# A change to a kernel

A Trainium2 kernel in raw Bass for eight cores. Each change is traced through the code before it is run; then its result is given, and at the end why.

## The inputs

From the reference program:

~~~python
D_MODEL = 1024
BATCH = 8
SEQ = 2048
DEPTH = 1
DEC_BATCH = 128
DEC_SEQ = 1
PAST_LEN = 16384
MIX = D_MODEL
POOL_WIDTH = MIX // 2
POOL_WINDOWS = (2, 4, 8, 16)
POOL_GROUPS = len(POOL_WINDOWS)
POOL_GROUP_W = POOL_WIDTH // POOL_GROUPS
POOL_HIST = max(POOL_WINDOWS) - 1
CONV_CH = MIX - POOL_WIDTH
CONV_K = 31
CONV_HIST = CONV_K - 1
IN_COLS = POOL_WIDTH + 2 * CONV_CH
N_MEM = 256
MEM_HEADS = 4
MEM_HEAD_DIM = D_MODEL // MEM_HEADS
D_FF = -(-8 * D_MODEL // (3 * 256)) * 256
EPS = 1e-6
def setup_inputs(seed: int = 0) -> dict:
    key = jax.random.key(seed)
    ks = jax.random.split(key, 32)
    f32 = jnp.float32
    def nrm(k, shape, scale=1.0):
        return jax.random.normal(k, shape, f32) * scale
    def gain(k, shape):
        return 1.0 + 0.05 * jax.random.normal(k, shape, f32)
    return {
        "x_prompt": nrm(ks[0], (BATCH, SEQ, D_MODEL)),
        "x_sample": nrm(ks[1], (DEC_BATCH, DEC_SEQ, D_MODEL)),
        "mem_prompt": nrm(ks[2], (BATCH, N_MEM, D_MODEL)),
        "state_pool": nrm(ks[3], (DEPTH, DEC_BATCH, POOL_HIST, POOL_WIDTH)),
        "state_conv": nrm(ks[4], (DEPTH, DEC_BATCH, CONV_HIST, CONV_CH), 0.5),
        "cache_mem_k": nrm(ks[5], (DEPTH, DEC_BATCH, N_MEM, MEM_HEADS, MEM_HEAD_DIM)),
        "cache_mem_v": nrm(ks[6], (DEPTH, DEC_BATCH, N_MEM, MEM_HEADS, MEM_HEAD_DIM)),
        "g_mix": gain(ks[7], (DEPTH, D_MODEL)),
        "w_in": nrm(ks[8], (DEPTH, D_MODEL, IN_COLS), D_MODEL ** -0.5),
        "pool_map_w": nrm(ks[9], (DEPTH, POOL_GROUPS, POOL_GROUP_W, POOL_GROUP_W), POOL_GROUP_W ** -0.5),
        "pool_map_b": nrm(ks[10], (DEPTH, POOL_WIDTH), 0.02),
        "pool_scale": gain(ks[11], (DEPTH, POOL_WIDTH)),
        "conv_dw_w": nrm(ks[12], (DEPTH, CONV_K, CONV_CH), CONV_K ** -0.5),
        "conv_dw_b": nrm(ks[13], (DEPTH, CONV_CH), 0.02),
        "conv_ln_g": gain(ks[14], (DEPTH, CONV_CH)),
        "conv_ln_b": nrm(ks[15], (DEPTH, CONV_CH), 0.02),
        "w_out": nrm(ks[16], (DEPTH, MIX, D_MODEL), MIX ** -0.5),
        "g_attn": gain(ks[17], (DEPTH, D_MODEL)),
        "g_mem": gain(ks[18], (DEPTH, D_MODEL)),
        "w_q": nrm(ks[19], (DEPTH, D_MODEL, D_MODEL), D_MODEL ** -0.5),
        "w_k": nrm(ks[20], (DEPTH, D_MODEL, D_MODEL), D_MODEL ** -0.5),
        "w_v": nrm(ks[21], (DEPTH, D_MODEL, D_MODEL), D_MODEL ** -0.5),
        "w_o": nrm(ks[22], (DEPTH, D_MODEL, D_MODEL), D_MODEL ** -0.5),
        "g_ffn": gain(ks[23], (DEPTH, D_MODEL)),
        "w_gate": nrm(ks[24], (DEPTH, D_MODEL, D_FF), D_MODEL ** -0.5),
        "w_up": nrm(ks[25], (DEPTH, D_MODEL, D_FF), D_MODEL ** -0.5),
        "w_down": nrm(ks[26], (DEPTH, D_FF, D_MODEL), D_FF ** -0.5),
        "g_final": gain(ks[27], (D_MODEL,)),
    }
~~~

## The kernel

This version passes the check below. Parts that the changes do not touch are left out, as marked.

~~~python
from contextlib import ExitStack
import numpy as np
import concourse.bass as bass
import concourse.mybir as mybir
from concourse.bass_utils import run_bass_kernel_spmd
F32 = mybir.dt.float32
BF16 = mybir.dt.bfloat16
AF = mybir.ActivationFunctionType
ALU = mybir.AluOpType
AX = mybir.AxisListType
D = 1024
SEQ = 2048
NS = 16
# ... lines 14 to 16 left out
POOL_W = (2, 4, 8, 16)
# ... lines 18 to 21 left out
QT = ((0, 1), (2,), (3,), (4,))
# ... lines 23 to 29 left out
C_GMIX, C_GATT, C_GFFN, C_GMEM, C_GFIN = 0, 8, 16, 24, 32
C_PB, C_PS, C_CB, C_LG, C_LB = 40, 44, 48, 52, 56
C_EPS, C_L16 = 60, 61
# ... lines 33 to 39 left out
STAGE = {e: s for s, es in {
    "sample_sums": ("win_sp", "win_s", "ect", "ect_sum", "cy_s"),
    "softmax_stats": ("mx", "nb", "rc", "mx_s", "nb_s", "rc_s"),
    "norm_rstd": ("lnv", "rstd", "tln", "trs", "s_ln", "s_rstd"),
# ... lines 44 to 56 left out
    def up(self, name, *key, by=1):
        stage = STAGE.get(name, name)
        if stage not in self.sem:
            self.sem[stage] = self.es.enter_context(self.nc.semaphore(stage))
        self.count[stage] = self.count.get(stage, 0) + by
        self.value[(name,) + key] = self.sem[stage], self.count[stage]
        return self.sem[stage], by
    def dma(self, name, *key):
        return self.up(name, *key, by=16)
    def at(self, *key):
        return (None, 1) if self.counting else self.value[key]
# ... lines 68 to 75 left out
    def take(self, freed_by, skip=(), tag=None):
        while self.next in skip:
            self.next = (self.next + 1) % 8
        b = self.next
        self.next = (b + 1) % 8
        old = self.freed_by.get(b)
        self.freed_by[b] = freed_by
        self.of[tag or freed_by] = b
        return b, old
def hcol(t):
    return 16 if t == 4 else TILES[t][0]
def norm_cols(key):
    if key[0] == "mem":
        return 0, NMEM
    if key[0] == "n2":
        return ATT[key[1]], 512
    return TILES[key[1]]
NORMS = ([("n1", 0), ("n1", 1), ("n1", 2), ("n1", 3), ("mem", 0), ("n1", 4)] + [("n2", a) for a in range(4)]
         + [("n3", t) for t in FFN_TILES] + [("n4", t) for t in FFN_TILES])
NORM_BEFORE = {k: NORMS[i - 1] for i, k in enumerate(NORMS) if i}
FFN_STEPS = [(bk, t, j) for bk in range(NBK) for t in FFN_TILES for j in range(BLOCKS[bk][1])]
TILE_STEPS = [(bk, t) for bk in range(NBK) for t in FFN_TILES]
# ... lines 98 to 104 stand in the diff
    return t <= 2
def acc_of(key):
    return 1 if key == ("n4", 0) else 2 if key[0] == "mem" else 0
def acc_before(key):
    before = [k for k in NORMS[:NORMS.index(key)] if acc_of(k) == acc_of(key) and adder(k) != "sums"]
    return before[-1] if before else None
def p_slot(n):
    return n % 2 if n < 4 else (2, 0, 1)[(n - 4) % 3]
P_BEFORE = {n: max([i for i in range(n) if p_slot(i) == p_slot(n)], default=None) for n in range(NU)}
def build_program():
    nc = bass.Bass("TRN2", target_bir_lowering=False)
    def din(name, shape):
        return nc.dram_tensor(name, list(shape), F32, kind="ExternalInput").ap()
    def dout(name, shape):
        return nc.dram_tensor(name, list(shape), F32, kind="ExternalOutput").ap()
    x_d = din("x", [128, 8, NT])
    mem_d = din("mem", [128, 8, NMEM])
    sp_d = din("sp", [128, 4, 15, NS])
    sc_d = din("sc", [128, 4, 30, NS])
    ck_d = din("ck", [NS, 128, 8, NMEM])
    cv_d = din("cv", [NS, 128, 2, D])
    w_in_d = din("w_in", [128, 12, 8, 128])
# ... lines 127 to 143 left out
    with ExitStack() as es:
# ... lines 145 to 152 left out
        X = buf(0, 66048, F32, "p (k t) -> p k t", k=8)
        H = buf(66048, 33024, BF16, "p (k t) -> p k t", k=8)
        con = buf(99072, 1680, F32)
# ... lines 156 to 161 left out
        F = 103168
# ... lines 163 to 169 left out
        diag = buf(F + 79336, 8192, BF16, "p (g k j) -> p g k j", g=16, k=8)
# ... lines 171 to 175 left out
        mnt = H[:, 4:8, 1552:2064].rearrange("p i (j m) -> p i j m", j=2)
# ... lines 177 to 179 left out
        mem = buf(F + 32768, 8192, F32, "p (k m) -> p k m", k=8)
# ... lines 181 to 183 left out
        sq = buf(F + 102400, 4096, F32, "p (i x) -> p i x", i=2)
# ... lines 185 to 218 left out
        epsc = con[:, C_EPS:C_EPS + 1]
        def col(c, n=1):
            return con[:, c:c + n]
# ... lines 222 to 235 left out
        def tensor_program(e, S):
# ... lines 237 to 249 left out
            def norm_sum(key):
                n = norm_cols(key)[1]
                b = bank_for("lnv", *key)
                if adder(key) == "sums":
                    for k in range(8):
                        e.wait_ge(*S.at("sq", *key, k))
                        e.matmul(out=bank(b)[:, 0:n], lhsT=onesf, rhs=sq[:, k % 2, 0:n], start=(k == 0), stop=(k == 7)).then_inc(
                            *S.up("sums", *key, k))
                    return
                e.wait_ge(*S.at(adder(key), *key, 7))
                e.matmul(out=bank(b)[:, 0:n], lhsT=onesf, rhs=acc[acc_of(key)][:, 0:n], start=True, stop=True).then_inc(
                    *S.up("sum", *key))
# ... lines 262 to 269 left out
            def w_in_pair(t, j):
                n, h0 = TILES[t][1], hcol(t)
                rhs = [H[:, k, h0:h0 + n] for k in range(8)]
                if t == 0:
                    e.wait_ge(*S.at("w_in%d" % j))
                b = bank_for("glu", t, j)
                for k in range(8):
                    if j == 0:
                        e.wait_ge(*S.at("h", "n1", t, k))
                    i = e.matmul(out=bank(b)[:, 0:n], lhsT=w_in[:, 2 * j, k, :], rhs=rhs[k], start=(k == 0), stop=(k == 7))
                i.then_inc(*S.up("v_ps", t, j))
                b = bank_for("gr" if late(t) else "sig", t, j)
                group(bank(b)[:, 0:n], [(w_in[:, 2 * j + 1, k, :], rhs[k]) for k in range(8)]).then_inc(*S.up("g_ps", t, j))
# ... lines 283 to 302 left out
            def conv(q, cs=range(4)):
                for c in cs:
                    b = bank_for("cyv", QT[q][-1], c)
                    if q == 0 and c == 0:
                        e.wait_ge(*S.at("diag"))
                    e.wait_ge(*S.at("rc%d" % (c // 2), q, 3))
                    for k in range(8):
                        for h in range(4):
                            i = e.matmul(out=bank(b)[32 * h:32 * h + 32, :], lhsT=diag[:, 4 * c + h, k, :],
# ... lines 312 to 334 left out
            def memory_rows(js, w, name, ready):
                for j in js:
                    if j % 2 == 0 and name == "k":
                        e.wait_ge(*S.at("w_k%d" % (j // 2)))
                    if j == 0:
                        if name == "v":
                            e.wait_ge(*S.at(ready))
                        e.wait_ge(*S.at("h", "mem", 0, 7))
                    b = bank_for(name + "_st", j)
                    group(bank(b)[:, 0:256], [(w(k, j), mnt[:, k // 2, k % 2, :]) for k in range(8)]
# ... lines 345 to 415 left out
                vb = ring[:, (NS + k) % 3, :].rearrange("p (c n) -> p c n", c=2)
                for mc in range(2):
                    for h in range(4):
                        i = e.matmul(out=bank(7)[32 * h:32 * h + 16, 256:512], lhsT=pz[:, 2 * h + mc, 16 * k:16 * k + 16],
                                     rhs=vb[:, mc, h * 256:h * 256 + 256], start=(k == 0 and mc == 0),
                                     stop=(k == NS - 1 and mc == 1), skip_group_check=True)
                i.then_inc(*S.up("kv_used", NS + k))
            def sample_o_turn():
                b = bank_for("oT")
                e.wait_ge(*S.at("o_s"))
                for c in range(2):
                    i = e.transpose(out=bank16(b)[:, c, :], in_=o_s[:, c * 128:c * 128 + 128], identity=idb)
                i.then_inc(*S.up("to_ps"))
            def sample_out():
                b = bank_for("xs")
                e.wait_ge(*S.at("oT"))
                for d in range(8):
                    i = group(small(b)[:, d, :], [(w_o[:, i8, d * 128:(d + 1) * 128],
                                                   oT[:, i8 % 2, 32 * (i8 // 2):32 * (i8 // 2) + 16]) for i8 in range(8)])
                i.then_inc(*S.up("xs_ps"))
            e.wait_ge(*S.at("onesf"))
# ... lines 437 to 462 stand in the diff
            conv(1, (2, 3))
            w_out_part(0, range(8))
            w_out_part(1, range(8))
            ln_sums(2)
            norm_sum(("n1", 4))
            w_in_a(3)
            pool_map(1)
            w_in_pair(4, 0)
            w_in_pair(4, 1)
            conv(2)
            w_in_pair(4, 2)
            w_in_pair(4, 3)
            ln_sums(3)
            w_out_part(2, range(8))
            w_in_a(4)
            pool_map(2)
            b = bank_for("s_rstd")
            e.wait_ge(*S.at("s_acc"))
            e.matmul(out=bank(b)[:, 0:NS], lhsT=onesf, rhs=ss[:, 8, :], start=True, stop=True).then_inc(*S.up("s_sum"))
            conv(3)
            w_out_part(3, range(8))
# ... lines 484 to 496 left out
            for n in range(NU):
# ... lines 498 to 515 left out
                if n == 12:
                    norm_sum(("n3", 2))
# ... lines 518 to 543 left out
            for bk, (j0, nj) in enumerate(BLOCKS):
                for t in FFN_TILES:
                    for j in range(nj):
# ... lines 547 to 549 left out
                        if bk == 0 and t == 2 and j == 2:
                            norm_sum(("n3", 3))
# ... lines 552 to 554 left out
                        if bk == NBK - 1 and j == 0 and t in (4, 1, 0):
                            norm_sum(("n4", FFN_TILES[FFN_TILES.index(t) - 2]))
                        if j == 0 and pending:
                            down(*pending)
                        if bk == 0 and t == 3 and j == 1:
                            norm_sum(("n3", 4))
                        if bk == 0 and t == 4 and j == 0:
                            norm_sum(("n3", 1))
                        if bk == 0:
# ... lines 564 to 576 left out
                            if t == 1 and j == 2:
                                norm_sum(("n3", 0))
# ... lines 579 to 581 left out
            norm_sum(("n4", 1))
            norm_sum(("n4", 0))
        def scalar_program(e, S):
            def squares(key, k0, k1, ready):
                c0, n = norm_cols(key)
                src = mem if key[0] == "mem" else X
                for k in range(k0, k1):
                    if k == 0:
                        for r in ready:
                            e.wait_ge(*S.at(*r))
                    if k >= 2:
                        e.wait_ge(*S.at(adder(key), *key, k - 2 if adder(key) == "sums" else max(k - 2, 1)))
                    elif key in NORM_BEFORE:
                        e.wait_ge(*S.at(adder(NORM_BEFORE[key]), *NORM_BEFORE[key], 7))
                    e.activation(out=sq[:, k % 2, 0:n], in_=src[:, k, c0:c0 + n], func=AF.Square).then_inc(*S.up("sq", *key, k))
            def norm_rstd(key):
                n = norm_cols(key)[1]
                r, s = acc[acc_of(key)][:, 0:n], bank(B_("lnv", *key))[:, 0:n]
                if key[0] == "n1" and late(key[1]):
                    r = late_scale[key[1]]
                    if key[1] == 2:
                        s = s.rearrange("p (i x) -> p i x", i=2)
                if adder(key) == "sums":
                    e.wait_ge(*S.at("sums", *key, 7))
                else:
                    e.wait_ge(*S.at("sum", *key))
                e.activation(out=r, in_=s, func=AF.Ln, scale=1.0 / D, bias=epsc).then_inc(
                    *S.up("lnv", *key))
                e.wait_ge(*S.at("lnv", *key))
                e.activation(out=r, in_=r, func=AF.Exp, scale=-0.5).then_inc(*S.up("rstd", *key))
            def sigmoid(t, j):
                n = TILES[t][1]
                i = GATES.index((t, j))
                if late(t):
                    e.wait_ge(*S.at("gr", t, j))
                    e.activation(out=sg[:, i % 2, 0:n], in_=sg[:, i % 2, 0:n], func=AF.Sigmoid).then_inc(*S.up("sig", t, j))
                else:
                    e.wait_ge(*S.at("g_ps", t, j))
                    e.wait_ge(*S.at("glu", *GATES[i - 2]))
                    e.activation(out=sg[:, i % 2, 0:n], in_=bank(B_("sig", t, j))[:, 0:n], func=AF.Sigmoid).then_inc(
                        *S.up("sig", t, j))
            def a_copies(t):
                c0, n, o = PROMPT[t]
                for j in range(4):
                    e.wait_ge(*S.at("a_ps", t, j))
                    src = bank(B_("a_sb", t, j))
                    if j == 0:
                        e.wait_ge(*S.at("a_halo", Q_OF[t]))
                    e.activation(out=a[:, j, 15 + o:15 + o + n], in_=src[:, c0:c0 + n], func=AF.Copy).then_inc(
                        *S.up("a_sb", t, j))
            def conv_copy(q, cs=range(4)):
                for c in cs:
                    e.wait_ge(*S.at("conv_ps", q, c))
                    src = bank(B_("cyv", QT[q][-1], c))
# ... lines 636 to 638 left out
                    for t in QT[q]:
                        c0, n, o = PROMPT[t]
                        y0 = 264 * (t == 1) + c0
                        e.activation(out=H[:, 4 + c, hcol(t) + c0:hcol(t) + c0 + n], in_=src[:, o:o + n], func=AF.Identity,
                                     bias=col(C_CB + c))
                        e.activation(out=cy[:, c, y0:y0 + n], in_=src[:, o:o + n], func=AF.Identity, bias=col(C_CB + c)).then_inc(
# ... lines 645 to 649 left out
            def ln_squares(t):
                n, y0 = TILES[t][1], 264 * (t == 1)
                for c in range(4):
# ... lines 653 to 657 left out
                    e.activation(out=sqc[:, c, 0:n], in_=cy[:, c, y0:y0 + n], func=AF.Square).then_inc(*S.up("lsq", t, c))
# ... lines 659 to 684 left out
            def token_rstd(at):
                r = rs16[:, 4 * at:4 * at + 4]
                e.wait_ge(*S.at("tsum", at))
                e.activation(out=r, in_=bank(B_("tln", at))[:, 0:4], func=AF.Ln, scale=1.0 / D, bias=epsc).then_inc(
                    *S.up("tln", at))
                e.wait_ge(*S.at("tln", at))
                e.activation(out=r, in_=r, func=AF.Exp, scale=-0.5, bias=col(C_L16)).then_inc(*S.up("trs", at))
            def exps(n):
                e.wait_ge(*S.at("nb", n))
                if P_BEFORE[n] is not None:
                    e.wait_ge(*S.at("t_ps", P_BEFORE[n]))
                if n == 4:
                    e.wait_ge(*S.at("v_ps", 7))
                for h in range(4):
                    e.activation(out=pr[p_slot(n)][:, h * 256:(h + 1) * 256],
                                 in_=bank(B_("ex", n, h // 2 * 2 + 1))[:, (h % 2) * 256:(h % 2) * 256 + 256], func=AF.Exp,
                                 scale=rs16[:, n:n + 1], bias=stat[:, n % 3, 1, h:h + 1],
                                 accum_out=stat[:, n % 3, 2, h:h + 1]).then_inc(*S.up("ex", n, h))
            def turned(n):
                e.wait_ge(*S.at("t_ps", n))
                if n % 4 == 0 and n:
                    e.wait_ge(*S.at("av_ps", n // 4 - 1, 7))
# ... lines 707 to 720 stand in the diff
            norm_rstd(("n1", 2))
            sigmoid(2, 0)
            sigmoid(2, 1)
            squares(("n1", 3), 0, 4, [("x3a",)])
            sigmoid(2, 2)
            e.wait_ge(*S.at("x3b"))
            squares(("n1", 3), 4, 8, [])
            sigmoid(2, 3)
# ... lines 729 to 735 stand in the diff
            sigmoid(3, 0)
            ln_rstd(0)
# ... lines 738 to 743 stand in the diff
            conv_copy(1, (0, 1))
            mapped(0)
            mapped(1)
            conv_copy(1, (2, 3))
            ln_squares(2)
            squares(("n1", 4), 0, 8, [("x4",)])
            ln_rstd(2)
            norm_rstd(("n1", 4))
            a_copies(3)
            ln_silu(2)
            mapped(2)
            sigmoid(4, 0)
            sigmoid(4, 1)
            conv_copy(2)
            ln_squares(3)
            sigmoid(4, 2)
            sigmoid(4, 3)
            e.wait_ge(*S.at("xo", 0, 7))
            e.activation(out=ss[:, 0:8, :], in_=X[:, :, 0:NS], func=AF.Square).then_inc(*S.up("s_sq"))
            ln_rstd(3)
            ln_silu(3)
            a_copies(4)
            mapped(3)
            squares(("n2", 0), 0, 8, [("xo", 2, 7)])
# ... lines 768 to 788 left out
            for n in range(NU):
                exps(n)
                if n == 6:
                    squares(("n2", 3), 0, 8, [("xo", 0, 7), ("xo", 1, 7)])
                if n == 10:
                    squares(("n3", 2), 0, 8, [("xa", 0, 7)])
                if n >= 2:
                    turned(n - 2)
                if n < 3:
                    squares(("n2", 1), 3 * n, min(3 * n + 3, 8), [("xo", 3, 7)])
# ... lines 799 to 806 left out
                if n in (4, 5):
                    squares(("n2", 2), 4 * n - 16, 4 * n - 12, [("xo", 4, 7)])
# ... lines 809 to 812 left out
                if n == 13:
                    norm_rstd(("n3", 2))
# ... lines 815 to 818 left out
            for bk, (j0, nj) in enumerate(BLOCKS):
                for i, t in enumerate(FFN_TILES):
                    n = TILES[t][1]
                    for j in range(nj):
# ... lines 823 to 828 left out
                        if bk == 0:
                            if t == 2 and j == 0:
                                turned(15)
                            if t == 2 and j in (0, 1):
                                squares(("n3", 3), 4 * j, 4 * j + 4, [("xa", 1, 7)])
                            if t == 2 and j == 2:
                                norm_rstd(("n3", 3))
                            if t == 2 and j in (3, 4):
                                squares(("n3", 4), 4 * j - 12, 4 * j - 8, [("xa", 2, 7)])
                            if t == 3 and j == 1:
                                norm_rstd(("n3", 4))
                            if t == 3 and j in (3, 4):
                                squares(("n3", 1), 4 * j - 12, 4 * j - 8, [("xa", 3, 7)])
                            if t == 4 and j == 0:
                                norm_rstd(("n3", 1))
# ... lines 844 to 846 left out
                            if t == 1 and j == 0:
                                squares(("n3", 0), 0, 8, [("xs",)])
                            if t == 1 and j == 2:
                                norm_rstd(("n3", 0))
                        if bk == NBK - 1 and i >= 1 and j >= 1:
                            squares(("n4", FFN_TILES[i - 1]), 2 * j - 2, 2 * j, [("xf", bk, FFN_TILES[i - 1], 7)])
                        if bk == NBK - 1 and i >= 2 and j == 0:
                            norm_rstd(("n4", FFN_TILES[i - 2]))
            squares(("n4", 0), 0, 8, [("xf", NBK - 1, 0, 7)])
            norm_rstd(("n4", 1))
            norm_rstd(("n4", 0))
        def chunk_adds(e, S, key, k1, k2):
            n, name, t = norm_cols(key)[1], adder(key), acc[acc_of(key)]
            for k in range(k1, k2):
                if k == 1:
                    before = acc_before(key)
                    if before:
                        if before[0] == "n2":
                            e.wait_ge(*S.at("tsum", before[1]))
                        elif before[0] == "n1" and late(before[1]):
                            e.wait_ge(*S.at("sum", *before))
                        else:
                            e.wait_ge(*S.at("h", *before, 7))
                else:
                    e.wait_ge(*S.at(name, *key, k - 1))
                e.wait_ge(*S.at("sq", *key, k))
                e.tensor_tensor(out=t[:, 0:n], in0=sq[:, 0, 0:n] if k == 1 else t[:, 0:n], in1=sq[:, k % 2, 0:n],
                                op=ALU.add).then_inc(*S.up(name, *key, k))
        def vector_program(e, S):
            def norm_rows(key, gain, dst, src=None, ks=range(8)):
                c0, n = norm_cols(key)
                src = X if src is None else src
                e.wait_ge(*S.at("rstd", *key))
                for k in ks:
# ... lines 881 to 889 stand in the diff
                        e.wait_ge(*S.at("x2%s" % "ab"[k // 4]))
                    e.tensor_scalar(out=H[:, k, c0:c0 + n], in0=X[:, k, c0:c0 + n], scalar1=col(C_GMIX + k), scalar2=None,
                                    op0=ALU.mult).then_inc(*S.up("h", "n1", t, k))
            def by_scale(t, out, src):
                r = late_scale[t]
                if t == 2:
                    out, src = [v.rearrange("p (i x) -> p i x", i=2) for v in (out, src)]
                return e.tensor_tensor(out=out, in0=src, in1=r, op=ALU.mult)
            def gate(t, j):
                n, i = TILES[t][1], GATES.index((t, j))
                e.wait_ge(*S.at("g_ps", t, j))
                if j == 0:
                    e.wait_ge(*S.at("rstd", "n1", t))
                if i >= 2:
                    e.wait_ge(*S.at("glu", *GATES[i - 2]))
                by_scale(t, sg[:, i % 2, 0:n], bank(B_("gr", t, j))[:, 0:n]).then_inc(*S.up("gr", t, j))
            def a_late(t):
                c0, n, o = PROMPT[t]
                r = late_scale[t]
                for j in range(4):
                    e.wait_ge(*S.at("a_ps", t, j))
                    src = bank(B_("a_dv", t, j))
                    if t == 2 and j == 0:
                        e.wait_ge(*S.at("a_halo", 1))
                    if t == 0:
                        e.tensor_tensor(out=sp[:, j, 15, :], in0=src[:, 0:NS], in1=r[:, 0:NS], op=ALU.mult).then_inc(
                            *S.up("as", j))
                    out = a[:, j, 15 + o:15 + o + n]
                    if t == 2:
                        by_scale(t, out, src).then_inc(*S.up("a_dv", t, j))
                    else:
                        e.tensor_tensor(out=out, in0=src[:, c0:c0 + n], in1=r[:, c0:c0 + n], op=ALU.mult).then_inc(
                            *S.up("a_dv", t, j))
            def h1(t):
# ... lines 924 to 926 left out
                norm_rows(("n1", t), C_GMIX, lambda k: H[:, k, h0:h0 + n])
            def h3(t, ks=range(8)):
# ... lines 929 to 933 left out
                norm_rows(("n3", t), C_GFFN, lambda k: H[:, k, c0:c0 + n], ks=ks)
            def final(t):
                c0, n = TILES[t]
                norm_rows(("n4", t), C_GFIN, lambda k: X[:, k, c0:c0 + n])
            def glu(t, j):
                c0, n, o = PROMPT[t]
                e.wait_ge(*S.at("v_ps", t, j))
                e.wait_ge(*S.at("sig", t, j))
                v = bank(B_("glu", t, j))
                s = sg[:, GATES.index((t, j)) % 2, :]
                if late(t):
                    by_scale(t, s[:, 0:TILES[t][1]], s[:, 0:TILES[t][1]]).then_inc(*S.up("sr", t, j))
                    e.wait_ge(*S.at("sr", t, j))
                if t == 0:
                    if j == 0:
                        e.wait_ge(*S.at("g0"))
                    e.tensor_tensor(out=sc[:, j, 30, :], in0=v[:, 0:NS], in1=s[:, 0:NS], op=ALU.mult).then_inc(
                        *S.up("glu_s", j))
                if t >= 2:
                    e.wait_ge(*S.at("rc%d" % (j // 2), Q_OF[t] - 1, 3))
                    e.tensor_copy(out=G[:, j, 0:30], in_=G[:, j, 512:542]).then_inc(*S.up("g_halo", t, j))
                if t == 4:
                    e.tensor_tensor(out=gl[:, j, :], in0=v[:, 480:512], in1=s[:, 480:512], op=ALU.mult).then_inc(
                        *S.up("gl", j))
                if t >= 2:
                    e.wait_ge(*S.at("g_halo", t, j))
                e.tensor_tensor(out=G[:, j, 30 + o:30 + o + n], in0=v[:, c0:c0 + n], in1=s[:, c0:c0 + n], op=ALU.mult
                                ).then_inc(*S.up("glu", t, j))
# ... lines 962 to 1010 left out
            def h2(at, ready, ks=range(8)):
# ... lines 1012 to 1014 left out
                for k in ks:
# ... lines 1016 to 1034 left out
                e.wait_ge(*S.at("ex", n, 3))
                e.reciprocal(out=stat[:, i, 3, :], in_=stat[:, i, 2, :]).then_inc(*S.up("rc", n))
                e.wait_ge(*S.at("rc", n))
                for h in range(4):
                    p = pr[p_slot(n)][:, h * 256:(h + 1) * 256]
                    e.tensor_scalar(out=p, in0=p, scalar1=stat[:, i, 3, h:h + 1], scalar2=None, op0=ALU.mult).then_inc(
                        *S.up("prob", n, h))
            def sample_softmax():
                e.wait_ge(*S.at("kv_used", NS - 1))
                e.tensor_reduce(out=st_s[:, 0:1], in_=bank(7)[:, 0:256], axis=AX.X, op=ALU.max).then_inc(*S.up("mx_s"))
                e.wait_ge(*S.at("mx_s"))
                e.tensor_scalar(out=st_s[:, 1:2], in0=st_s[:, 0:1], scalar1=-0.0625, scalar2=None, op0=ALU.mult).then_inc(
                    *S.up("nb_s"))
                e.wait_ge(*S.at("ex_s"))
                e.reciprocal(out=st_s[:, 3:4], in_=st_s[:, 2:3]).then_inc(*S.up("rc_s"))
                e.wait_ge(*S.at("rc_s"))
                e.tensor_scalar(out=p_s, in0=p_s, scalar1=st_s[:, 3:4], scalar2=None, op0=ALU.mult).then_inc(*S.up("p_s"))
            e.wait_ge(*S.at("con"))
            e.tensor_tensor(out=diag.rearrange("p g k j -> p (g k) j"),
                            in0=col(C_WS, 128).unsqueeze(2).to_broadcast([128, 128, 32]),
                            in1=col(C_MASK, 32).unsqueeze(1).to_broadcast([128, 128, 32]), op=ALU.mult).then_inc(*S.up("diag"))
            e.tensor_tensor(out=pbs, in0=col(C_PB, 4), in1=col(C_PS, 4), op=ALU.mult).then_inc(*S.up("pbs"))
# ... lines 1057 to 1067 stand in the diff
            glu(2, 0)
            chunk_adds(e, S, ("n1", 3), 1, 4)
            gate(2, 2)
            glu(2, 1)
            chunk_adds(e, S, ("n1", 3), 4, 8)
# ... lines 1073 to 1082 stand in the diff
            ln_stats(1)
            ln_centre(1)
            glu(3, 1)
            ln_scale(0)
# ... lines 1087 to 1092 stand in the diff
            out_adds(0, range(4, 8))
            chunk_adds(e, S, ("n1", 4), 4, 8)
            out_adds(1, range(8))
            ln_stats(2)
            ln_centre(2)
            ln_scale(2)
            h1(4)
            glu(4, 0)
            glu(4, 1)
            glu(4, 2)
            glu(4, 3)
            out_adds(2, range(4))
            ln_stats(3)
            ln_centre(3)
            ln_scale(3)
            out_adds(2, range(4, 8))
            e.wait_ge(*S.at("s_sq"))
            e.tensor_reduce(out=ss[:, 8, :], in_=ss[:, 0:8, :].rearrange("p k b -> p b k"), axis=AX.X, op=ALU.add).then_inc(
                *S.up("s_acc"))
            chunk_adds(e, S, ("n2", 0), 1, 8)
            out_adds(3, range(8))
            ln_stats(4)
# ... lines 1115 to 1157 left out
            for i_step, (bk, t, j) in enumerate(FFN_STEPS):
# ... lines 1159 to 1168 left out
                if bk == 0 and t == 2 and j == 1:
                    chunk_adds(e, S, ("n3", 3), 4, 8)
# ... lines 1171 to 1180 left out
                if bk == NBK - 1 and j >= 1 and t != 2:
                    chunk_adds(e, S, ("n4", FFN_TILES[FFN_TILES.index(t) - 1]), max(2 * j - 2, 1), 2 * j)
                if bk == 0:
                    if t == 2 and j == 0:
                        chunk_adds(e, S, ("n3", 3), 1, 4)
                    if t == 2 and j == 3:
                        h3(3)
                    if t == 2 and j in (3, 4):
                        chunk_adds(e, S, ("n3", 4), max(4 * j - 12, 1), 4 * j - 8)
                    if t == 3 and j == 2:
                        h3(4)
                    if t == 3 and j in (3, 4):
                        chunk_adds(e, S, ("n3", 1), max(4 * j - 12, 1), 4 * j - 8)
# ... lines 1194 to 1202 left out
                    if t == 1 and j == 0:
                        chunk_adds(e, S, ("n3", 0), 1, 8)
# ... lines 1205 to 1209 left out
            chunk_adds(e, S, ("n4", 0), 1, 8)
            final(1)
            final(0)
        def gpsimd_program(e, S):
            def pooled(q, g):
                h0 = 16 if q == 0 else hcol(QT[q][0])
                w, src, x = POOL_W[g], pt[:, WIN_AT[g], :], a[:, g, :]
# ... lines 1217 to 1220 left out
                if q == 0:
                    o = 31
                    e.tensor_tensor(out=src[:, 15:31], in0=src[:, 15:31], in1=col(C_IC + 16 * g, 16), op=ALU.mult).then_inc(
                        *S.up("head", g))
                e.tensor_scalar(out=src[:, o:527], in0=src[:, o:527], scalar1=1.0 / w, scalar2=None, op0=ALU.mult).then_inc(
# ... lines 1226 to 1229 left out
                e.tensor_tensor(out=H[:, g, h0:h0 + 512], in0=src[:, 15:527], in1=x[:, 15:527], op=ALU.subtract).then_inc(
# ... lines 1231 to 1240 left out
            def windows(q, gs=range(4)):
                for g in gs:
# ... lines 1243 to 1252 left out
                    src, sh, i = a[:, g, :], 1, (0, 1, 1, 0)[g]
                    while sh < w:
# ... lines 1255 to 1262 left out
                        e.tensor_tensor(out=dst[:, lo:527], in0=src[:, lo:527], in1=src[:, lo - sh:527 - sh], op=ALU.add
                                        ).then_inc(*(S.up("win", q, g) if last else S.up("win_part", q, g, sh)))
                        src, i, sh = dst, 1 - i, 2 * sh
# ... lines 1266 to 1295 left out
                            e.wait_ge(*S.at("ect_sum", c, m))
                        e.tensor_tensor(out=ect[:, 0:m - k, :], in0=ect[:, 0:m - k, :], in1=ect[:, k:m, :], op=ALU.add).then_inc(
                            *S.up("ect_sum", c, k))
                        m = k
                    e.wait_ge(*S.at("ect_sum", c, 1))
                    e.tensor_scalar(out=cys[:, c, :], in0=ect[:, 0, :], scalar1=col(C_CS + c), scalar2=None, op0=ALU.add
                                    ).then_inc(*S.up("cy_s", c))
            def adds(key, k1, k2):
                chunk_adds(e, S, key, k1, k2)
            def load_kv(i):
                if i >= 3:
                    e.wait_ge(*S.at("kv_used", i - 3))
                src = ck_d[i] if i < NS else cv_d[i - NS]
                e.dma_start(out=ring[:, i % 3, :], in_=src.rearrange("p c n -> p (c n)")).then_inc(*S.dma("kv%d" % (i % 3), i))
            def load_j(bk, j):
                if bk >= 2:
                    e.wait_ge(*S.at("d_ps", bk - 2, 0, 7))
                e.dma_start(out=wj[bk % 2][j], in_=w_f_d[BLOCKS[bk][0] + j]).then_inc(*S.dma("wj%d%d" % (bk % 2, j), bk))
            def load_w_in(i):
                e.dma_start(out=w_in[:, 2 * i:2 * i + 2], in_=w_in_d[:, 2 * i:2 * i + 2]).then_inc(*S.dma("w_in%d" % i))
            load_w_in(0)
            e.memset(onesf, 1.0).then_inc(*S.up("onesf"))
# ... lines 1318 to 1331 stand in the diff
            e.wait_ge(*S.at("w_in5"))
            e.dma_start(out=wmap, in_=wmap_d).then_inc(*S.dma("wmap"))
            e.dma_start(out=idb, in_=id_d).then_inc(*S.dma("idb"))
            e.dma_start(out=w_out[:, 0:4], in_=w_out_d[:, 0:4]).then_inc(*S.dma("w_out0"))
            sample_windows()
            pooled_sample()
            e.wait_ge(*S.at("h", "mem", 0, 7))
            e.dma_start(out=w_out[:, 4:8], in_=w_out_d[:, 4:8]).then_inc(*S.dma("w_out1"))
            windows(0)
            a_halo(1)
            windows(1)
            a_halo(2)
            windows(2)
            for i in range(4):
                e.wait_ge(*S.at("g_ps", 4, i))
                e.dma_start(out=w_k[:, 2 * i:2 * i + 2], in_=w_k_d[:, 2 * i:2 * i + 2]).then_inc(*S.dma("w_k%d" % i))
            a_halo(3)
            windows(3, (0, 1))
            e.wait_ge(*S.at("conv_ps", 3, 3))
            e.dma_start(out=w_qt, in_=w_qt_d).then_inc(*S.dma("w_qt"))
            windows(3, (2, 3))
            e.wait_ge(*S.at("k_ps", 7))
# ... lines 1354 to 1404 left out
            load_j(1, 4)
            load_j(1, 5)
            for bk in (2, 3):
                for j in range(BLOCKS[bk][1]):
                    load_j(bk, j)
        def sync_program(e, S):
            def load_x(t):
                c0, n = TILES[t]
                e.dma_start(out=X[:, :, c0:c0 + n], in_=x_d[:, :, c0:c0 + n]).then_inc(*S.dma("x%d" % t))
            def load_x_halves(t):
                c0, n = TILES[t]
                for i in range(2):
                    e.dma_start(out=X[:, 4 * i:4 * i + 4, c0:c0 + n], in_=x_d[:, 4 * i:4 * i + 4, c0:c0 + n]).then_inc(
                        *S.dma("x%d%s" % (t, "ab"[i])))
            def shifted(q):
                for c in (0, 2):
                    for t in QT[q]:
                        e.wait_ge(*S.at("glu", t, c + 1))
                    if q:
                        e.wait_ge(*S.at("conv_ps", q - 1, c + 1))
                    for s in range(4):
                        e.dma_start(out=R[32 * s:32 * s + 32, c // 2], in_=G[:, c:c + 2, s:s + 540]).then_inc(
# ... lines 1427 to 1437 stand in the diff
            e.wait_ge(*S.at("w_in5"))
            e.dma_start(out=mem, in_=mem_d).then_inc(*S.dma("mem"))
            e.dma_start(out=sp[:, :, 0:15, :], in_=sp_d).then_inc(*S.dma("sp"))
            e.wait_ge(*S.at("cy_s", 3))
            for i in range(4):
                e.dma_start(out=cyp[32 * i:32 * i + 32], in_=cys[i:128:4]).then_inc(*S.dma("cyp"))
            e.dma_start(out=cs_d, in_=sc[:, :, 1:31, :]).then_inc(*S.dma("cs"))
            e.wait_ge(*S.at("sp"))
            e.wait_ge(*S.at("as", 3))
            e.dma_start(out=ps_d, in_=sp[:, :, 1:16, :]).then_inc(*S.dma("ps"))
            shifted(1)
            e.wait_ge(*S.at("pooled_s", 3))
            e.wait_ge(*S.at("a_dv", 2, 3))
            e.wait_ge(*S.at("ps"))
            e.wait_ge(*S.at("cs"))
            load_x(4)
            shifted(2)
            shifted(3)
            e.wait_ge(*S.at("a_sb", 4, 3))
            e.dma_start(out=pp_d, in_=a[:, :, 512:527]).then_inc(*S.dma("pp"))
            e.wait_ge(*S.at("gl", 3))
# ... lines 1459 to 1497 left out
def _consts():
# ... lines 1499 to 1502 left out
    c[:, C_EPS] = EPS
# ... lines 1504 to 1506 left out
def _prep(x_prompt, x_sample, mem_prompt, state_pool, state_conv, cache_mem_k, cache_mem_v,
# ... lines 1508 to 1510 left out
    con = _consts()
    def fm(v, n):
        return f(v).reshape(n, 128).T
    con[:, C_GMIX:C_GMIX + 8] = fm(g_mix[0], 8)
    con[:, C_GATT:C_GATT + 8] = fm(g_attn[0], 8)
    con[:, C_GFFN:C_GFFN + 8] = fm(g_ffn[0], 8)
    con[:, C_GMEM:C_GMEM + 8] = fm(g_mem[0], 8)
    con[:, C_GFIN:C_GFIN + 8] = fm(g_final, 8)
    con[:, C_PB:C_PB + 4] = fm(pool_map_b[0], 4)
    con[:, C_PS:C_PS + 4] = fm(pool_scale[0], 4)
    con[:, C_CB:C_CB + 4] = fm(conv_dw_b[0], 4)[CONV_ORDER]
    con[:, C_LG:C_LG + 4] = fm(conv_ln_g[0], 4)[CONV_ORDER]
    con[:, C_LB:C_LB + 4] = fm(conv_ln_b[0], 4)[CONV_ORDER]
    con[:, C_CS:C_CS + 4] = fm(conv_dw_b[0], 4)
    cw = f(conv_dw_w[0])
    for c in range(4):
        con[:, C_CW + c * CONV_K:C_CW + (c + 1) * CONV_K] = cw[:, c * 128:(c + 1) * 128].T
    taps = np.concatenate([cw, np.zeros((1, 512), np.float32)], 0).reshape(8, 4, 4, 32, 4)
    con[:, C_WS:C_WS + 128] = taps.transpose(1, 3, 2, 4, 0).reshape(128, 128)
# ... lines 1530 to 1536 left out
    shared = {
# ... lines 1538 to 1540 left out
        "consts": con, "ident": np.eye(128, dtype=np.float32),
    }
    in_maps = []
    for c in (range(NCORES) if cores is None else cores):
# ... lines 1545 to 1547 left out
        m["mem"] = _rows(f(mem_prompt[c]).T)
# ... lines 1549 to 1577 left out
~~~

## The check

Each version is built for the chip and then run in the instruction-level simulator with its race detector on. The run must end, and the outputs must be finite and agree with the reference within bounds. A version can fail by a data race, a semaphore race, a deadlock, NaN or inf, wrong values, a read of memory that it has not written, or a refusal by the build. The simulator fills memory that was never written with NaN and refuses most reads of bytes that still belong to an earlier tile.

## Change 1, to the kernel above

~~~diff
--- before.py
+++ after.py
@@ -98,7 +98,7 @@
 GATES = [(0, 0), (0, 1), (1, 0), (1, 1), (0, 2), (1, 2), (0, 3), (1, 3)] + [(t, j) for t in (2, 3, 4) for j in range(4)]
 WIN_AT = (0, 0, 1, 1)
 def adder(key):
-    if key in (("n1", 0), ("n1", 1)):
+    if key == ("n1", 0):
         return "sums"
     return "addg" if key == ("mem", 0) or key == ("n3", 2) or key[0] == "n2" and key[1] else "addv"
 def late(t):
@@ -437,26 +437,27 @@
             norm_sum(("n1", 0))
             w_in_pair(0, 0)
             w_in_pair(0, 1)
+            w_in_pair(1, 0)
             norm_sum(("n1", 1))
-            w_in_pair(1, 0)
             w_in_pair(1, 1)
             for j in (2, 3):
                 w_in_pair(0, j)
                 w_in_pair(1, j)
-            for j in range(4):
-                w_in_pair(2, j)
-                if j == 2:
-                    norm_sum(("n1", 2))
             w_in_a(0)
             w_in_a(1)
+            w_in_pair(2, 0)
+            w_in_pair(2, 1)
+            norm_sum(("n1", 2))
+            w_in_pair(2, 2)
+            w_in_pair(2, 3)
             norm_sum(("n1", 3))
             conv(0)
-            norm_sum(("mem", 0))
             for j in range(4):
                 w_in_pair(3, j)
                 if j == 1:
                     ln_sums(0)
                     ln_sums(1)
+                    norm_sum(("mem", 0))
             w_in_a(2)
             conv(1, (0, 1))
             pool_map(0)
@@ -707,14 +708,21 @@
                 u = n % 4
                 e.activation(out=pT[:, :, 128 * u:128 * u + 128], in_=bank16(B_("pT", n)), func=AF.Copy).then_inc(*S.up("pT", n))
             e.wait_ge(*S.at("con"))
+            e.activation(out=sq[:, 0, 0:1], in_=con[:, C_EPS:C_EPS + 1], func=AF.Square).then_inc(*S.up("table"))
+            e.wait_ge(*S.at("table"))
             squares(("n1", 0), 0, 8, [("x0",)])
             norm_rstd(("n1", 0))
-            squares(("n1", 1), 0, 8, [("x1",)])
+            squares(("n1", 1), 0, 4, [("x1",)])
             sigmoid(0, 0)
+            squares(("n1", 1), 4, 8, [])
+            sigmoid(0, 1)
             norm_rstd(("n1", 1))
-            sigmoid(0, 1)
-            for i in range(2, 8):
-                sigmoid(*GATES[i])
+            sigmoid(1, 0)
+            sigmoid(1, 1)
+            sigmoid(0, 2)
+            sigmoid(1, 2)
+            sigmoid(0, 3)
+            sigmoid(1, 3)
             squares(("n1", 2), 0, 4, [("x2a",)])
             e.wait_ge(*S.at("x2b"))
             squares(("n1", 2), 4, 8, [])
@@ -729,7 +737,6 @@
             norm_rstd(("n1", 3))
             squares(("mem", 0), 0, 8, [("mem",)])
             conv_copy(0)
-            norm_rstd(("mem", 0))
             conv_sample()
             ln_squares(0)
             ln_squares(1)
@@ -738,6 +745,7 @@
             ln_rstd(1)
             sigmoid(3, 1)
             ln_silu(0)
+            norm_rstd(("mem", 0))
             sigmoid(3, 2)
             ln_silu(1)
             sigmoid(3, 3)
@@ -881,9 +889,9 @@
                     e.scalar_tensor_tensor(out=dst(k), in0=src[:, k, c0:c0 + n], scalar=col(gain + k),
                                            in1=acc[acc_of(key)][:, 0:n], op0=ALU.mult, op1=ALU.mult).then_inc(
                         *S.up("h", *key, k))
-            def h_late(t):
+            def h_late(t, ks=range(8)):
                 c0, n = TILES[t]
-                for k in range(8):
+                for k in ks:
                     if t < 2 and k == 0:
                         e.wait_ge(*S.at("x%d" % t))
                     if t == 2 and k % 4 == 0:
@@ -1057,11 +1065,27 @@
             h_late(0)
             h_late(1)
             gate(0, 0)
-            for i in range(1, 8):
-                gate(*GATES[i])
-                glu(*GATES[i - 1])
+            chunk_adds(e, S, ("n1", 1), 1, 4)
+            gate(0, 1)
+            glu(0, 0)
+            chunk_adds(e, S, ("n1", 1), 4, 8)
+            glu(0, 1)
+            gate(1, 0)
+            gate(1, 1)
+            glu(1, 0)
+            gate(0, 2)
+            glu(1, 1)
+            gate(1, 2)
+            glu(0, 2)
+            gate(0, 3)
+            glu(1, 2)
+            gate(1, 3)
+            glu(0, 3)
             glu(1, 3)
-            h_late(2)
+            a_late(0)
+            h_late(2, range(4))
+            a_late(1)
+            h_late(2, range(4, 8))
             chunk_adds(e, S, ("n1", 2), 1, 8)
             gate(2, 0)
             gate(2, 1)
@@ -1073,10 +1097,7 @@
             gate(2, 3)
             glu(2, 2)
             glu(2, 3)
-            a_late(0)
-            a_late(1)
             h1(3)
-            norm_rows(("mem", 0), C_GMEM, lambda k: mnt[:, k // 2, k % 2, :], src=mem)
             glu(3, 0)
             ln_stats(0)
             ln_centre(0)
@@ -1087,6 +1108,7 @@
             glu(3, 2)
             ln_scale(1)
             glu(3, 3)
+            norm_rows(("mem", 0), C_GMEM, lambda k: mnt[:, k // 2, k % 2, :], src=mem)
             a_late(2)
             out_adds(0, range(4))
             chunk_adds(e, S, ("n1", 4), 1, 4)
@@ -1318,14 +1340,15 @@
             e.memset(G, 0.0).then_inc(*S.up("g0"))
             e.memset(a[:, :, 0:15], 0.0).then_inc(*S.up("a0"))
             e.memset(ones, 1.0).then_inc(*S.up("ones"))
-            e.wait_ge(*S.at("x0"))
+            e.wait_ge(*S.at("diag"))
             load_w_in(1)
             e.wait_ge(*S.at("w_in0"))
             load_w_in(2)
             e.wait_ge(*S.at("w_in1"))
             load_w_in(3)
+            e.wait_ge(*S.at("w_in2"))
+            load_w_in(4)
             e.wait_ge(*S.at("w_in3"))
-            load_w_in(4)
             load_w_in(5)
             sample_conv()
             adds(("mem", 0), 1, 8)
@@ -1427,11 +1450,11 @@
                             *S.dma("rc%d" % (c // 2), q, s))
             e.dma_start(out=con, in_=con_d).then_inc(*S.dma("con"))
             load_x(0)
-            e.wait_ge(*S.at("x0"))
+            e.wait_ge(*S.at("diag"))
             load_x(1)
-            e.wait_ge(*S.at("w_in1"))
+            e.wait_ge(*S.at("w_in2"))
             load_x_halves(2)
-            e.wait_ge(*S.at("x2b"))
+            e.wait_ge(*S.at("w_in4"))
             e.dma_start(out=sc[:, :, 0:30, :], in_=sc_d).then_inc(*S.dma("sc"))
             load_x_halves(3)
             shifted(0)
~~~

### Trace

1. Hunks in order.
 - `adder`: ("n1", 1) goes from "sums" to "addv". This touches acc[0], sq and semaphores addv, sum.
 - Tensor: the first pair of tile 1 precedes `norm_sum(("n1", 1))`; `w_in_a(0)` and `w_in_a(1)` precede the tile 2 pairs; the mem sum moves behind `ln_sums(1)`. Bank rotation changes.
 - Scalar: a one-column Square into sq[:, 0, 0:1] with semaphore "table"; squares of n1,1 split in two; the mem rstd moves behind `ln_silu(0)`.
 - `h_late` gains `ks`.
 - Vector: chunk adds of n1,1; gates and glus rewritten in order; `a_late(0)`, `a_late(1)` earlier; mem rows later.
 - GpSimd and sync: the waits that pace the w_in, x and sc loads change.

2. Who consumes the new adder? `norm_sum(("n1", 1))` now takes the second branch: it waits addv(n1,1,7), reads acc[0][:, 0:264] and raises "sum". `norm_rstd` picks `e.wait_ge(*S.at("sum", *key))`. No printed line still asks for sums of n1,1. Each name waited on is raised.

3. Is acc[0] safe? `acc_before(("n1", 1))` excludes n1,0, whose adder is "sums", so there is no wait, and n1,0 wrote late_scale[0] and not acc[0]. `acc_before(("n1", 2))` is now n1,1, which is late, so the add waits "sum" of n1,1 before overwriting acc[0]. That closes the matmul's read. norm_rstd of n1,1 writes late_scale[1]. The address of late_scale is left out, but it already had to survive adds of n1,2 and n1,3 into acc[0] in the passing order.

4. sq slots for n1,1. k=0 and k=1 wait sums(n1,0,7). k=2 and k=3 wait addv 1, which reads both slots. k=4 waits addv 2, k=7 waits addv 5. For n1,2, k=0 waits addv(n1,1,7). No slot is overwritten early. The table Square writes slot 0 after "con", and `e.wait_ge(*S.at("table"))` orders it before squares of n1,0. Its input column comes from the con DMA; its operands are plain fp32 SBUF. One more semaphore is created; the full count cannot be formed, and the Trainium skill gives 256 per core.

5. Could the split adds deadlock? Scalar runs squares 0 to 3, then sigmoid(0,0), which needs gr(0,0). Vector runs gate(0,0), adds 1 to 3, gate(0,1), glu(0,0), adds 4 to 7. Squares 2 and 3 need only add 1; gate(0,0) needs rstd(n1,0) and g_ps(0,0), both earlier. glu(0,0) needs sig(0,0), issued before squares 4. Squares 6 and 7 need adds 4 and 5, which follow glu(0,0). Then sigmoid(0,1) needs gr(0,1), already given. It moves on.

6. sg slots: `gate` waits glu(GATES[i - 2]). Gate(1,0) i=2 wants glu(0,0); (1,1) wants glu(0,1); (0,2) wants glu(1,0); (1,2) wants glu(1,1); (0,3) wants glu(0,2); (1,3) wants glu(1,2). Each stands before its gate on Vector. The scalar sigmoids follow GATES order, so glu(1,0), issued after gate(1,1), finds sig(1,0) reachable. Gates (2,0) and (2,1) want glu(0,3) and glu(1,3): present.

7. Banks, rotating over eight from b0, taking the left-out `w_in_a` as one bank per j:
 - lnv0 b0; (0,0) b1,b2; (0,1) b3,b4; (1,0) b5,b6; lnv1 b7.
 - (1,1) takes b0,b1 from lnv0 and glu(0,0). (0,2) takes gr(0,0), glu(0,1). (1,2) takes gr(0,1), glu(1,0). (0,3) takes gr(1,0), lnv1. (1,3) takes glu(1,1), gr(1,1).
 - `w_in_a(0)` takes b2 to b5 from (0,2) and (1,2); `w_in_a(1)` takes b6,b7,b0,b1 from (0,3) and (1,3).
 - (2,0),(2,1) take b2 to b5 from a(0); lnv2 b6 from a(1,0); (2,2) b7,b0; (2,3) b1 from a(1,3) and b2 from glu(2,0).
 Gate(1,1) runs before glu(1,0) but needs only glu(0,0)'s bank. Gate(1,3) needs glu(1,1), already done. glu(2,0) precedes gate(2,3). No cycle in this stretch.

8. Does early `a_late` trap Vector? `a_late(0)` needs a_ps(0), whose banks are freed by glus before it. Then h_late(2, 0..3), `a_late(1)`, h_late(2, 4..7): k=0 waits x2a and k=4 waits x2b through `k % 4 == 0`. Pair (2,0) needs h of tile 2 and banks from a(0), all earlier on Vector. Adds of n1,2 precede gate(2,0), and the lnv2 sum after (2,1) needs add 7. It drains. The a and sp[:, j, 15] writes come sooner; the sp DMA fills 0:15 only. Any overlay of sp or a is in left-out lines and decides nothing here.

9. The mem chain. `norm_sum(("mem", 0))` follows pair (3,1) and two ln_sums; these want lsq from `ln_squares`, which no longer sits behind the mem rstd on Scalar. The rstd follows `ln_silu(0)`, which wants ln_scale(0); Vector reaches it after glu(3,1), and sigmoid(3,1) precedes it on Scalar. Pair (3,2) follows the sum on Tensor, and sigmoid(3,2) follows the rstd: no loop. Bank count inside `ln_sums` is left out, but with one or two banks each the mem sum's bank was held by cyv of conv(0) or glu(3,0), both released earlier.

10. Late mem rows: GpSimd waits h(mem,7) before w_out1 and windows(0). `a_late(2)` wants a_halo(1), raised after windows(0). Vector runs the mem rows directly before `a_late(2)`, so the cycle does not form. glu(3,j) wants rc of q=1, from sync, which waits cy_s and as; sample_conv precedes this GpSimd wait and as(3) is early. pool_map(0) follows on Tensor, and no earlier Tensor step feeds the mem rows after that point. memory_rows waits h(mem,7), so mnt is read late enough.

11. Load pacing. Sync waits diag for x1, w_in2 for x2, w_in4 for sc and x3; GpSimd waits diag, w_in0, w_in1, w_in2, w_in3. Diag needs only con, which sync issues first. All are acyclic. Does dropping x2b lose data order? X tiles 2 and 3 and sc have separate readers: h_late waits x2a/x2b, squares wait x3a/x3b. The Trainium skill says two DMAs in flight on one semaphore can fill each other's count; the printed names differ per load, and the remaining STAGE entries are left out, so no finding rests there.

12. Weighing. No printed line gives a fault. The riskiest new access is the early use of acc[0] by n1,1 while n1,2 follows into the same tile; `e.wait_ge(*S.at("sum", *before))` closes it. The mem move is second, closed by the mem rows standing before `a_late(2)`. Remaining doubt lies in unseen overlays and STAGE. The forecast is a pass.

Verdict before the run: it passes the check (chance of passing: 81 in 100).

### Result

The version passed the check.

## Why change 1 passed

A near version deadlocked:

~~~text
DeadlockException: Deadlock detected!
simulate(): machine quiescent with 5 timeline(s) still parked — deadlock:
  Core 0: ACT waits for PE, PE waits for DVE, DVE waits for ACT.
  Core 0: ACT is stuck at I-6367 (EventSemaphore, just before kernel.py:609): sum (Sem103) is 1 and must be >= 2. PE I-307 (Matmult, kernel.py:260) would add 1, but comes 2 instructions after I-305, where PE is stuck; 13 more instructions would add to it.
  Core 0: PE is stuck at I-305 (EventSemaphore, just before kernel.py:260): glu (Sem150) is 8 and must be >= 9. DVE I-7708 (TensorTensor, kernel.py:968) would add 1, but comes 13 instructions after I-7695, where DVE is stuck; 11 more instructions would add to it.
[cut]
~~~

From that version to this one:

~~~diff
--- before.py
+++ after.py
@@ -444,9 +444,9 @@
                 w_in_pair(0, j)
                 w_in_pair(1, j)
+            w_in_a(0)
+            w_in_a(1)
             w_in_pair(2, 0)
             w_in_pair(2, 1)
-            w_in_a(0)
             norm_sum(("n1", 2))
-            w_in_a(1)
             w_in_pair(2, 2)
             w_in_pair(2, 3)
@@ -722,9 +722,9 @@
             sigmoid(0, 2)
             sigmoid(1, 2)
+            sigmoid(0, 3)
+            sigmoid(1, 3)
             squares(("n1", 2), 0, 4, [("x2a",)])
-            sigmoid(0, 3)
             e.wait_ge(*S.at("x2b"))
             squares(("n1", 2), 4, 8, [])
-            sigmoid(1, 3)
             norm_rstd(("n1", 2))
             sigmoid(2, 0)
@@ -1078,18 +1078,17 @@
             gate(1, 2)
             glu(0, 2)
-            h_late(2, range(4))
-            chunk_adds(e, S, ("n1", 2), 1, 4)
             gate(0, 3)
             glu(1, 2)
-            h_late(2, range(4, 8))
-            chunk_adds(e, S, ("n1", 2), 4, 8)
             gate(1, 3)
             glu(0, 3)
             glu(1, 3)
             a_late(0)
+            h_late(2, range(4))
+            a_late(1)
+            h_late(2, range(4, 8))
+            chunk_adds(e, S, ("n1", 2), 1, 8)
             gate(2, 0)
             gate(2, 1)
             glu(2, 0)
-            a_late(1)
             chunk_adds(e, S, ("n1", 3), 1, 4)
             gate(2, 2)
@@ -1454,7 +1453,7 @@
             e.wait_ge(*S.at("diag"))
             load_x(1)
-            e.wait_ge(*S.at("w_in1"))
+            e.wait_ge(*S.at("w_in2"))
             load_x_halves(2)
-            e.wait_ge(*S.at("w_in3"))
+            e.wait_ge(*S.at("w_in4"))
             e.dma_start(out=sc[:, :, 0:30, :], in_=sc_d).then_inc(*S.dma("sc"))
             load_x_halves(3)
~~~

The tightest place is the bank that `norm_sum(("n1", 2))` takes. On Vector, `gate(2, 0)` waits `rstd` of ("n1", 2), which Scalar makes only after that sum. So the bank's previous user must be released before `gate(2, 0)` in Vector's order. This rule comes from the code.

In the near version the pairs (2,0) and (2,1) came before `w_in_a(0)`. Counting over eight banks, (2,0) holds b2,b3, (2,1) holds b4,b5, and `w_in_a(0)` takes b6,b7,b0,b1. The sum then gets b2, freed by `glu(2, 0)`, which follows `gate(2, 0)`. The message fits: PE needs `glu` at 9 with 8 given, and the ninth glu is (2,0); ACT needs `sum` at 2. DVE is stuck 13 instructions before the multiply of `glu(2, 0)`, and counting back 13 in the code lands on the `rstd` wait of `gate(2, 0)`; the printed part of the message does not name that line.

Here `w_in_a(0)` takes b2 to b5 and `w_in_a(1)` b6,b7,b0,b1, before the pairs reuse b2 to b5. The sum lands on b6, released by the first multiply of `a_late(1)`, and `a_late(1)` stands before `gate(2, 0)`. With `w_in_a(0)` and `w_in_a(1)` both ahead of the pairs, the move of `a_late(1)` is needed too. In the kernel before the change the same count puts the sum on b0, freed by `glu(1, 3)`, also ahead of that gate.

On a chip. No chip run of this version is shown, and a pass in the simulator leaves that open.

The trace in hindsight. Step 8 is inexact in saying that the banks of `w_in_a(0)` are freed by glus: b3 and b5 are freed by the gates (0,2) and (1,2), which also stand earlier on Vector. Step 7 decided it: its "lnv2 b6 from a(1,0)" recounts correctly, and step 8 places `a_late(1)` ahead of the gate. Neither step states that `gate(2, 0)` waits the `rstd` that this very sum feeds, and step 12 ranks the reuse of acc[0] above this bank, so the narrowest margin was passed over. Step 7 rested on the left-out `w_in_a` taking one bank per j; the near run's wait for the ninth glu supports that count. Step 9's bank count for `ln_sums` and step 8's overlay of `sp` and `a` rested on left-out lines; the pass settles them for the simulator only. The 264 columns in step 2 are also not printed as the tile's width.

To carry over. When matmul groups are reordered over rotating PSUM banks, recount which earlier group holds the bank each norm sum takes, and check that its release precedes, on the releasing engine, every wait that depends on that sum.
